# A change to a kernel

A Trainium2 kernel in raw Bass. Each change is traced through the code before it is run; then its result is given, and at the end why.

## The inputs

From the reference program:

~~~python
D_MODEL = 1024
BATCH = 1
SEQ = 256
DEPTH = 1
DEC_BATCH = 8
DEC_SEQ = 1
PAST_LEN = 2048
PAGE_SIZE = 128
CONV_DIM = D_MODEL
CONV_W = 3
HEAD_DIM = 64
N_HEADS = D_MODEL // HEAD_DIM
N_KV = max(N_HEADS // 8, 1)
GROUP = N_HEADS // N_KV
WINDOW = 128
ATTN_BLOCK = 128
ATTN_SCALE = HEAD_DIM ** -0.5
N_BUCKETS = 32
MAX_DISTANCE = 128
NEG_INF = -1e30
N_EXPERTS = 32
TOP_K = 4
D_EXPERT = D_MODEL
SWIGLU_ALPHA = 1.702
SWIGLU_LIMIT = 7.0
MOE_BLOCK = 128
EPS = 1e-5
IN_SPLITS = (CONV_DIM, CONV_DIM, CONV_DIM, N_HEADS * HEAD_DIM, N_KV * HEAD_DIM, N_KV * HEAD_DIM, D_MODEL, D_MODEL)
IN_DIM = sum(IN_SPLITS)
kernel_name = 'hybrid_shortconv_swa_moe_step'
_drawn_inputs = setup_inputs
def setup_inputs(seed: int = 0) -> dict:
    key = jax.random.key(seed)
    ks = jax.random.split(key, 24)
    def nrm(k, shape, s):
        return jax.random.normal(k, shape, jnp.float32) * s
    win_buf = min(WINDOW, PAST_LEN)
    return {
        'x_prompt': nrm(ks[0], (BATCH, SEQ, D_MODEL), 1.0),
        'x_sample': nrm(ks[1], (DEC_BATCH, DEC_SEQ, D_MODEL), 1.0),
        'state_conv': nrm(ks[2], (DEPTH, DEC_BATCH, CONV_W - 1, CONV_DIM), 1.0),
        'cache_k_win': nrm(ks[3], (DEPTH, DEC_BATCH, win_buf, N_KV, HEAD_DIM), 1.0),
        'cache_v_win': nrm(ks[4], (DEPTH, DEC_BATCH, win_buf, N_KV, HEAD_DIM), 1.0),
        'rel_bias': nrm(ks[5], (N_BUCKETS, N_HEADS), 0.5),
        'attn_norm_w': 1.0 + nrm(ks[6], (DEPTH, D_MODEL), 0.01),
        'w_in': nrm(ks[7], (DEPTH, D_MODEL, IN_DIM), D_MODEL ** -0.5),
        'conv_w': nrm(ks[8], (DEPTH, CONV_W, CONV_DIM), CONV_W ** -0.5),
        'q_norm_w': 1.0 + nrm(ks[9], (DEPTH, HEAD_DIM), 0.01),
        'k_norm_w': 1.0 + nrm(ks[10], (DEPTH, HEAD_DIM), 0.01),
        'sinks': nrm(ks[11], (DEPTH, N_HEADS), 0.5),
        'w_out': nrm(ks[12], (DEPTH, D_MODEL, D_MODEL), D_MODEL ** -0.5),
        'ffn_norm_w': 1.0 + nrm(ks[13], (DEPTH, D_MODEL), 0.01),
        'w_router': nrm(ks[14], (DEPTH, D_MODEL, N_EXPERTS), D_MODEL ** -0.5),
        'b_router': nrm(ks[15], (DEPTH, N_EXPERTS), 0.01),
        'w_up': nrm(ks[16], (DEPTH, N_EXPERTS, D_MODEL, 2 * D_EXPERT), D_MODEL ** -0.5),
        'b_up': nrm(ks[17], (DEPTH, N_EXPERTS, 2 * D_EXPERT), 0.01),
        'w_down': nrm(ks[18], (DEPTH, N_EXPERTS, D_EXPERT, D_MODEL), D_EXPERT ** -0.5),
        'b_down': nrm(ks[19], (DEPTH, N_EXPERTS, D_MODEL), 0.01),
    }
def setup_inputs(seed=0):
    import zlib
    import numpy as np
    out = dict(_drawn_inputs(seed))
    spreads = {}
    factors = {'q_norm_w': 8.0,
     'k_norm_w': 4.485,
     'sinks': 41.36,
     'b_up': 8.0,
     'b_down': 8.0,
     'b_router': 2.928}
    for name, (base, spread) in spreads.items():
        noise = np.random.default_rng([zlib.crc32(name.encode()), seed]).standard_normal(out[name].shape)
        drawn = base * np.exp(spread * noise) if base else spread * noise
        out[name] = __import__('jax').numpy.asarray(drawn.astype(out[name].dtype))
    for name, factor in factors.items():
        out[name] = (out[name] * factor).astype(out[name].dtype)
    return out
~~~

## The kernel

This version passes the check below. Parts that the changes do not touch are left out, as marked.

~~~python
from contextlib import ExitStack
import numpy as np
import concourse.bass as bass
from concourse import mybir
from concourse.alu_op_type import AluOpType as ALU
F32 = mybir.dt.float32
BF16 = mybir.dt.bfloat16
I32 = mybir.dt.int32
ACT = mybir.ActivationFunctionType
AX = mybir.AxisListType
D = 1024
SEQ, DEC = 256, 8
NT = SEQ + DEC
KT = D // 128
# ... lines 15 to 20 stand in the diff
EPS = 1e-5
NEG = -1e30
ALPHA, LIMIT = 1.702, 7.0
TOK = [(0, 128), (128, 128), (256, DEC)]
CAP = 64
PASSES = -(-NT // CAP)
PAIRS = NE // 2
# ... lines 28 to 32 left out
UP_CHUNKS, DOWN_CHUNKS = 4, 2
PAIR_CHUNKS = UP_CHUNKS + DOWN_CHUNKS
# ... lines 35 to 41 left out
ODD, EVEN = 0, -PAIR_CHUNKS
# ... lines 43 to 47 left out
def place(c):
    return (c + 3) % SLOTS
# ... lines 50 to 56 stand in the diff
    p = np.arange(128)
    c[:, C_ID:C_ID + 128] = np.eye(128)
    c[:, C_BLK:C_BLK + 128] = (p[:, None] // HD) == (p[None, :] // HD)
    c[:, C_TRI:C_TRI + 128] = p[:, None] < p[None, :]
    c[:, C_ONE:C_ONE + 128] = 1.0
    c[:, C_IOTA:C_IOTA + CAP + 1] = np.arange(CAP + 1)
    rel = np.arange(128)
    exact = NBUCKET // 2
    far = exact + (np.log(np.maximum(rel, 1).astype(np.float32) / np.float32(exact))
                   / np.float32(np.log(MAXDIST / exact)) * np.float32(NBUCKET - exact)).astype(np.int32)
# ... lines 67 to 74 stand in the diff
    groups = [("q", 0), ("q", 1), ("cg", 0), ("xin", 0), ("bg", 0), ("gc", 0),
              ("cg", 1), ("xin", 1), ("bg", 1), ("gc", 1), ("ga", 0), ("ga", 1)]
    for c, (kind, half) in enumerate(groups):
        tiles += [(kind, c + 1, j, 4 * half + j) for j in range(4)]
    return tiles
TILES = tile_list()
CHUNK_COL = {"q": QC, "cg": CG, "xin": XIN, "bg": BG, "gc": GC, "ga": GA}
UNITS = [(0, 0), (1, 0), (1, 4), (0, 4)]
# ... lines 83 to 91 left out
def plan():
    after = {n: [] for n in range(len(TILES))}
# ... lines 94 to 97 left out
    after[3].append(("square_in", 2))
    for j in range(1, 9, 2):
        after[j + 3] += [("squares", j), ("qknorm", j)]
        after[j + 4].append(("qknorm", j + 1))
        for d in (2, 3):
            if j + d < 9:
                after[j + 1 + d].append(("square_in", j + d))
# ... lines 105 to 119 stand in the diff
        after[39 + n].append(("split", n))
    steps = [("anorm", 0), ("s_cols", 0)]
    for n in range(len(TILES)):
        steps.append(("tile", n))
# ... lines 124 to 130 stand in the diff
BRANCH = [("out", (2, 0)), ("out", (0, 0)), ("x_cols", 0), ("rms", 2), ("out", (0, 1)), ("x_cols", 1), ("logits", 2),
          ("s_split", 0), ("out", (1, 0)), ("x_cols", 2), ("rms", 0), ("part", (0, 0, 5)), ("groups", 0), ("x_cols", 3),
# ... lines 133 to 139 stand in the diff
for _s in STEPS + BRANCH + [("x_turn", n) for n in range(4)]:
    _n += FILLS_OF.get(_s[0], 1)
    FILL[_s] = _n
PRE_FILLS = _n
# ... lines 144 to 158 left out
    def __init__(self, sem, base=0):
        self.sem, self.n = sem, base
# ... lines 161 to 163 left out
def build(nc, x_prompt, x_sample, state_conv, cache_k, cache_v, rel_bias, attn_norm_w, w_in, conv_w, q_norm_w,
          k_norm_w, sinks, w_out, ffn_norm_w, w_router, b_router, w_up, b_up, w_down, b_down, consts,
          y_prompt, y_sample, conv_prompt, k_prompt, v_prompt, conv_sample, k_sample, v_sample):
    with ExitStack() as ctx:
        def sb(name, shape, dt=F32):
            return ctx.enter_context(nc.sbuf_tensor(name, shape, dt))
        def sem(name):
            return ctx.enter_context(nc.semaphore(name))
        ring = sb("ring", [128, SLOTS, SLOT])
        x = sb("x", [128, 3, D])
        hn = sb("hn", [128, 3, D])
        cst = sb("cst", [128, C_N])
        rows = sb("rows", [128, 128])
        cols = sb("cols", [128, V_N])
        rb = sb("rb", [NBUCKET, NH])
# ... lines 179 to 192 stand in the diff
        flag = sb("flag", [1, 4], I32)
        AREA = 8 * NT * 4 + KT * (NT + 2) + 2 * NT + 3 * 2048
        area = sb("area", [128, AREA])
# ... lines 196 to 202 left out
        one = Area(0)
        hT = one.take(KT * NT).rearrange("p (k n) -> p k n", k=KT)
        yc = one.take(KT * NT).rearrange("p (k n) -> p k n", k=KT)
        ya = one.take(KT * NT).rearrange("p (k n) -> p k n", k=KT)
# ... lines 207 to 209 left out
        qT = one.take(KT * NT).rearrange("p (k n) -> p k n", k=KT)
        xw = qT
        rstd = tmp[:, 1, :]
        squares = [tmp[:, 0, :], tmp[:, 1, :], rt[:]]
        table = one.take(2048).rearrange("p (h s) -> p h s", h=8)
        prob = one.take(2048).rearrange("p (h s) -> p h s", h=8)
        probT = one.take(2048).rearrange("p (b h q) -> p b h q", b=2, h=8)
        hn_flat = hn[:].rearrange("p m d -> p (m d)")
        k_cache = ya.rearrange("p k n -> p (k n)")[:, 0:1024].rearrange("p (b f) -> p b f", b=DEC)
# ... lines 219 to 224 stand in the diff
        v_blocks = yc[:, 1, 0:SEQ]
        k_last, v_last = yc[:, 2, 0:128], yc[:, 2, 128:256]
        k_new, v_new = yc[:, 3, 0:32], yc[:, 3, 32:64]
        conv_blocks = hn[:, 1, 0:KT * 32]
        sprobT = sb("sprobT", [128, 128])
        stage = [hn[:, 0, :], conv_row[:]]
        xrow = conv_row
# ... lines 232 to 236 left out
        at = [BASE + n * SLOT for n in range(4)]
# ... lines 238 to 242 left out
        two = Area(at[2])
# ... lines 244 to 256 left out
        two.at = at[3]
# ... lines 258 to 292 left out
        t32 = sb("t32", [128, 3, NE])
        gate = sb("gate", [128, 3, NE])
        rank = sb("rank", [128, NE])
        top8 = sb("top8", [128, 3, 8])
        flag_f32 = sb("flag_f32", [1, 1])
# ... lines 298 to 309 stand in the diff
        consts_loaded = sem("consts_loaded")
        anorm_loaded = sem("anorm_loaded")
# ... lines 312 to 326 left out
        misc_full = sem("misc_full")
        misc_free = sem("misc_free")
# ... lines 329 to 344 left out
        sink_col_loaded = sem("sink_col_loaded")
        sq_ready = sem("sq_ready")
        qk_normed = sem("qk_normed")
# ... lines 348 to 353 stand in the diff
        v_moved = sem("v_moved")
        kv_stored = sem("kv_stored")
        blocks_turned = sem("blocks_turned")
# ... lines 357 to 361 left out
        staging_cleared = sem("staging_cleared")
        prob_moved = sem("prob_moved")
        probT_ready = sem("probT_ready")
        sexp_in = sem("sexp_in")
        sexp_done = sem("sexp_done")
        sprob_ready = sem("sprob_ready")
# ... lines 368 to 442 left out
        def _(sp):
# ... lines 444 to 538 left out
            for b in range(PAIR_CHUNKS):
                turn = PAIR_CHUNKS + b
# ... lines 541 to 556 left out
            for b in range(PAIR_CHUNKS):
                turn = 2 * PAIR_CHUNKS * (PAIRS // 2 - 1) + ODD + b
# ... lines 559 to 589 left out
            for q in (2, 3):
                f = slice(256 * q, 256 * q + 256)
                sp.dma_start(y_sample.rearrange("b t d -> (b t) d")[:, f],
                             sample_out[32 * q:32 * q + DEC, :]).then_inc(final_stored, 16)
# ... lines 594 to 604 left out
        def _(pool):
            pool.wait_ge(cleared, 1)
            for q in range(4):
# ... lines 608 to 614 stand in the diff
                                       [[128, 32], [32 * 128, 4 * DEC], [1, 32]])).then_inc(k_cache_loaded, 16)
            pool.dma_start(w_router_sb, w_router.rearrange("(k p) e -> p k e", p=128)).then_inc(wr_loaded, 16)
            pool.dma_start(brouter[:], bass.AP(b_router.tensor, b_router.offset, [[0, 128], [1, NE]])).then_inc(wr_loaded, 16)
            pool.dma_start(fnorm[:].rearrange("p (q r) -> p q r", r=ROWS),
                           ffn_norm_w.rearrange("(q p r) -> p q r", p=128, r=ROWS)).then_inc(fnorm_loaded, 16)
            pool.wait_ge(rev_stored, 16)
# ... lines 621 to 629 stand in the diff
            pool.dma_start(k_sample[0, :, 0:WIN - 1].rearrange("b s h d -> b (s h d)"),
                           cache_k[:, 1:WIN].rearrange("b s h d -> b (s h d)")).then_inc(stored, 16)
            pool.dma_start(v_sample[0, :, 0:WIN - 1].rearrange("b s h d -> b (s h d)"),
                           cache_v[:, 1:WIN].rearrange("b s h d -> b (s h d)")).then_inc(stored, 16)
            pool.wait_ge(blocks_turned, V_TURNED)
            pool.wait_ge(v_cache_loaded, 16)
            for q in range(4):
                pool.dma_start(v_cache[0:1, :, 32 * q:32 * q + 32], v_new[32 * q + 24:32 * q + 32]).then_inc(vnew_loaded, 16)
# ... lines 638 to 641 left out
            pool.wait_ge(blocks_turned, K_TURNED)
# ... lines 643 to 649 left out
            def move_blocks(u):
                pool.wait_ge(prob_ready, u + 1)
                if u:
                    pool.wait_ge(probT_ready, u)
                for b, qi, kj in moves(u):
                    dst = stage[b][32 * kj:32 * kj + 32].rearrange("p (h a c) -> p h a c", h=8, a=4)[:, :, qi]
                    src = prob[32 * qi:32 * qi + 32, :, 128 * b + 32 * kj:128 * b + 32 * kj + 32]
# ... lines 657 to 674 stand in the diff
                pool.dma_start(conv_prompt[0, 0].rearrange("j (t q r) -> q j t r", q=4, r=32)[q], old).then_inc(stored, 16)
                pool.dma_start(conv_sample[0, :, 1, :].rearrange("b (t q r) -> q b t r", q=4, r=32)[q], new).then_inc(stored, 16)
            pool.wait_ge(misc_free, FILL["values", 3])
            pool.wait_ge(bias_cast, SPLITS)
            for c in range(3):
                rows_ = slice(32 * c, 32 * c + 32)
                for q in range(4):
                    part = slice(32 * q, 32 * q + 32)
                    pool.dma_start(bias_up[rows_, 512 * q:512 * q + 512], up_parts[part, c]).then_inc(bias_moved, 16)
                    pool.dma_start(bias_down[rows_, 256 * q:256 * q + 256], down_parts[c][part]).then_inc(bias_moved, 16)
            pool.wait_ge(stored, 16 * 11)
        @block.scalar
        def _(act):
            act.dma_start(x[:, 1, 0:512], x_prompt[0, 128:256, 0:512]).then_inc(x_loaded[1][0], 16)
            act.dma_start(ident, consts[:, C_ID:C_ID + 128]).then_inc(ident_loaded, 16)
# ... lines 690 to 699 left out
            def raw_columns(h):
                act.wait_ge(x_halves, 2 * h + 2)
                for k in range(4):
                    o = 1024 + 512 * h + 128 * k
                    ins = nc.scalar.activation(xw[:, 4 * h + k, 128:256], pA[:, o:o + 128], ACT.Copy,
                                               scale=cols[:, V_ANORM + 4 * h + k:V_ANORM + 4 * h + k + 1])
                ins.then_inc(raw_act, 1)
            act.wait_ge(misc_free, FILL["anorm", 0])
            raw_columns(0)
            raw_columns(1)
            act.wait_ge(x_loaded[1][1], 16)
# ... lines 711 to 717 stand in the diff
            sigs = 0
            for what, a in STEPS:
                if what == "square_in":
                    act.wait_ge(tile_free_dve, 1 if a == 0 else a + 2)
                    if a >= 3:
                        act.wait_ge(qk_normed, a - 2)
                    src = kT if a == 0 else qT[:, a - 1, :]
                    nc.scalar.activation(squares[a % 3], src, ACT.Square).then_inc(sq_ready, 1)
                elif what == "qknorm":
                    act.wait_ge(misc_free, FILL["squares" if a else "square", a - (a + 1) % 2 if a else 0])
                    nc.scalar.activation(squares[a % 3], squares[a % 3], ACT.Sqrt).then_inc(rt_out, 1)
                elif what == "tile":
# ... lines 730 to 733 left out
                    elif kind in ("gc", "ga"):
# ... lines 735 to 737 left out
                        else:
                            act.wait_ge(qk_normed, 9)
# ... lines 740 to 742 left out
                elif what == "exp":
                    keys = WIN * (UNITS[a][0] + 1)
                    act.wait_ge(prob_biased, a + 1)
                    for h in range(8):
                        nc.scalar.activation(prob[:, h, 0:keys], prob[:, h, 0:keys], ACT.Exp,
                                             bias=stat[:, 16 + h:17 + h], accum_out=stat[:, 24 + h:25 + h])
                    nc.scalar.activation(stat[:, 32:40], stat[:, 32:40], ACT.Exp).then_inc(exp_done, 1)
                elif what == "split":
                    if a == 0:
                        act.wait_ge(bias_loaded, 16 * 8)
                        act.wait_ge(probT_ready, 3)
                    else:
# ... lines 755 to 764 stand in the diff
                    a, half = a
                    r = TOK[a][1]
# ... lines 767 to 770 left out
                    for h in ((0, 1) if a == 2 else (half,)):
# ... lines 772 to 774 left out
                        ins = nc.scalar.activation(hn[0:r, a, f], x[0:r, a, f], ACT.Square,
                                                   accum_out=stat[0:r, 2 * a + h:2 * a + h + 1])
                    if h == 1:
                        ins.then_inc(norm_sq, 1)
                elif what == "half":
# ... lines 780 to 782 left out
                    ins = nc.scalar.activation(hn[:, 1, f], x[:, 1, f], ACT.Square, accum_out=stat[:, 3 + a:4 + a])
# ... lines 784 to 793 left out
            for n, a in enumerate((2, 0, 1)):
                r = TOK[a][1]
                act.wait_ge(ex_in, n + 1)
                nc.scalar.activation(gate[0:r, a, :], lg[0:r, a, :], ACT.Exp,
                                     bias=stat[0:r, 52 + a:53 + a]).then_inc(ex_out, 1)
# ... lines 799 to 802 left out
            def hn_split(n):
                m, h = HN_HALVES[n]
                src = hn[:, m, 512 * h:512 * h + 512]
# ... lines 806 to 876 left out
        def _(dve):
            V = nc.vector
            step = Count(dve_step)
            def link(ins):
                ins.then_inc(dve_step, 1)
                dve.wait_ge(dve_step, step.next())
            misc = Count(misc_full)
            def misc_bank():
                n = misc.next()
                dve.wait_ge(misc_full, n)
                return pM[:, (n - 1) % 2, :]
# ... lines 888 to 895 left out
            def columns(n):
                m, k0, nk = COLS[n]
                t0, r = TOK[m]
                src = misc_bank()[:, 0:nk * r].rearrange("p (k n) -> p k n", k=nk)
# ... lines 900 to 910 left out
            for what, a in STEPS:
# ... lines 912 to 914 left out
                elif what == "s_cols":
                    weighted(0, KT, SEQ, DEC, misc_bank()[:, 0:KT * DEC]).then_inc(misc_free, 1)
# ... lines 917 to 919 left out
                    ins = squared(1)
# ... lines 921 to 925 left out
                    V.tensor_scalar(stat[:, 8:11], stat[:, 8:11], 1.0 / D, EPS, ALU.mult, ALU.add).then_inc(norm_in, 1)
                    dve.wait_ge(norm_rt, 1)
                    V.reciprocal(stat[:, 12:15], stat[:, 8:11]).then_inc(norm_inv, 1)
                elif what == "vectors":
                    V.tensor_copy(cols[:, V_FNORM:], misc_bank()[:, V_FNORM:V_N]).then_inc(misc_free, 1)
                    dve.wait_ge(misc_free, FILL["vectors", 0])
# ... lines 932 to 938 stand in the diff
                    if a == 0:
                        V.tensor_copy(rstd, misc_bank()[:, 0:NT]).then_inc(misc_free, 1)
                        dve.wait_ge(misc_free, FILL["rstd", 0])
                    if kind in ("k", "q", "v"):
                        dve.wait_ge(tile_full, a + 1)
                        dst = {"k": kT, "v": vT, "q": qT[:, t, :]}[kind]
                        if a < RAW_TILES:
                            V.tensor_tensor(dst, src, rstd, ALU.mult).then_inc(tile_free_dve, 1)
                        else:
                            V.tensor_copy(dst, src).then_inc(tile_free_dve, 1)
# ... lines 949 to 989 left out
                elif what == "square":
                    V.tensor_scalar(squares[0], misc_bank()[:, 0:NT], 1.0 / HD, EPS, ALU.mult, ALU.add).then_inc(misc_free, 1)
                elif what == "squares":
                    V.tensor_scalar(squares[a % 3], misc_bank()[:, 0:NT], 1.0 / HD, EPS, ALU.mult,
                                    ALU.add).then_inc(misc_free, 1)
                    b = misc_bank()
                    for h in range(2):
                        ins = V.tensor_scalar(squares[(a + 1) % 3][HD * h:HD * h + HD], b[HD - HD * h:2 * HD - HD * h, 0:NT],
                                              1.0 / HD, EPS, ALU.mult, ALU.add)
                    ins.then_inc(misc_free, 1)
                elif what == "qknorm":
                    rt_ = squares[a % 3]
                    dve.wait_ge(rt_out, a + 1)
                    link(V.reciprocal(rt_, rt_))
                    dst, w = (kT, V_KN) if a == 0 else (qT[:, a - 1, :], V_QN)
                    ins = V.scalar_tensor_tensor(out=dst, in0=dst, scalar=cols[:, w:w + 1], in1=rt_,
                                                 op0=ALU.mult, op1=ALU.mult)
                    if a == 0:
# ... lines 1008 to 1013 stand in the diff
                    V.transpose(v_new, vT[:, NT - 32:NT]).then_inc(blocks_turned, 1)
                elif what == "k_rows":
                    dve.wait_ge(qk_normed, 1)
                    V.transpose(k_last, kT[:, 128:256])
                    V.transpose(k_new, kT[:, NT - 32:NT]).then_inc(blocks_turned, 1)
                elif what == "state_cols":
                    dve.wait_ge(state_loaded, 16 * 4)
# ... lines 1021 to 1031 stand in the diff
                    link(V.transpose(k_cacheT.rearrange("p b s -> p (b s)"), k_cache.rearrange("p b f -> p (b f)")))
                    V.tensor_copy(k_cacheT[:, :, 0], kT[:, SEQ:NT]).then_inc(blocks_turned, 1)
                elif what == "bias":
                    q, t0 = UNITS[a]
                    keys = WIN * (q + 1)
# ... lines 1037 to 1040 left out
                    for kv in range(NKV):
                        ins = V.scalar_tensor_tensor(
# ... lines 1043 to 1047 left out
                elif what == "peak":
                    q, t0 = UNITS[a]
                    keys = WIN * (q + 1)
# ... lines 1051 to 1059 left out
                elif what == "norm":
                    keys = WIN * (UNITS[a][0] + 1)
# ... lines 1062 to 1064 left out
                    for h in range(8):
                        ins = V.tensor_scalar(prob[:, h, 0:keys], prob[:, h, 0:keys], stat[:, 40 + h:41 + h], None,
                                              ALU.mult)
                    ins.then_inc(prob_ready, 1)
                elif what == "turn":
                    dve.wait_ge(prob_moved, MOVED[a])
                    for b in range(UNITS[a][0] + 1):
                        ins = V.transpose(probT[:, b].rearrange("p h q -> p (h q)"), stage[b])
                    ins.then_inc(probT_ready, 1)
                elif what == "values":
                    q, t0 = UNITS[a]
                    b = misc_bank()
                    dst = ya[:].rearrange("p (kv j) n -> p kv j n", kv=NKV)
# ... lines 1078 to 1106 stand in the diff
                    V.tensor_tensor(raw_down, raw_down, down_parts[a], ALU.subtract).then_inc(bias_left, 1)
                elif what == "conv_rows":
                    V.transpose(conv_blocks.rearrange("p (t r) -> p t r", r=32),
                                cx[:, :, SEQ - 22:SEQ + 2 + DEC]).then_inc(blocks_turned, 1)
            V.tensor_copy(count_w.rearrange("p a n -> p (a n)"), cst[:, C_TRI:C_TRI + 256])
            dve.wait_ge(wr_loaded, 32)
            for k in range(KT):
                ins = V.tensor_scalar(w_router_sb[:, k, :], w_router_sb[:, k, :],
                                      cols[:, V_FNORM + k:V_FNORM + k + 1], None, ALU.mult)
            ins.then_inc(wr_ready, 1)
            def select(i):
                return V.tensor_copy(sel[0:96], cst[0:96, C_SEL:C_SEL + NE + 2][:, bass.ds(i * 2, 2)].unsqueeze(2)
                                     .to_broadcast([96, 2, CAP])).then_inc(sel_ready, 1)
# ... lines 1120 to 1124 left out
            for what, a in BRANCH:
                if what == "out":
                    a, half = a
                    r = TOK[a][1]
                    for h in ((0, 1) if a == 2 else (half,)):
# ... lines 1130 to 1139 left out
                        for j in range(4):
                            ins = V.tensor_tensor(xs, pB[32 * j:32 * j + DEC, h, :], xs, ALU.add)
# ... lines 1142 to 1180 left out
                elif what == "count":
# ... lines 1182 to 1188 left out
                    if a == 0:
# ... lines 1190 to 1192 left out
                        for j in range(3):
                            ins = V.tensor_scalar(s_pos[32 * j:32 * j + DEC, 0:NE], t32[0:DEC, 2, :], -1.0, None, ALU.add)
# ... lines 1195 to 1266 left out
                def link(ins):
                    nonlocal n
                    n += 1
                    ins.then_inc(dve_step, 1)
                    dve.wait_ge(dve_step, LINKS * g + (step0 + n))
# ... lines 1272 to 1422 left out
        def _(pe):
            fills = Count(misc_full)
            def misc_bank():
                if fills.n >= 2:
                    pe.wait_ge(misc_free, fills.n - 1)
                return pM[:, (fills.next() - 1) % 2, :]
            def matmul(out, w, m, start=True, stop=True):
                return pe.matmul(out, w, m, start=start, stop=stop, skip_group_check=True)
            def tr(out, src):
                return pe.transpose(out, src, ident[0:src.shape[0], 0:src.shape[0]])
# ... lines 1433 to 1445 left out
            for what, a in STEPS:
# ... lines 1447 to 1511 left out
                elif what == "square":
# ... lines 1513 to 1516 left out
                    matmul(b[:, 0:NT], cst[:, C_BLK:C_BLK + 128], squares[0]).then_inc(misc_full, 1)
                elif what == "squares":
                    b = [misc_bank(), misc_bank()]
                    pe.wait_ge(sq_ready, a + 2)
                    for h in range(2):
                        s = slice(HD * h, HD * h + HD)
                        for i in range(2):
                            c = HD * (h ^ i)
# ... lines 1525 to 1537 stand in the diff
                    pe.wait_ge(qk_normed, 9 if t0 else 5)
                    if a:
                        pe.wait_ge(prob_biased, a)
                    for t in range(4):
                        for kv in range(NKV):
                            s = slice(HD * kv, HD * kv + HD)
# ... lines 1544 to 1547 left out
                elif what == "values":
# ... lines 1549 to 1552 left out
                    for kv in range(NKV):
                        for b in range(q + 1):
                            for odd in range(2):
                                mm = matmul(o[HD * odd:HD * odd + HD, 256 * kv:256 * kv + 256],
                                            v_row[:, b + 1 - q, HD * kv:HD * kv + HD],
                                            probT[:, b, 4 * kv + odd:4 * kv + 4:2, :],
                                            start=(b == 0), stop=(b == q))
# ... lines 1560 to 1593 stand in the diff
            def out_part(a, n, k0, k1):
                w = ring[:, place(W_IN_CHUNKS + n), :].rearrange("p (k n) -> p k n", k=KT)
# ... lines 1596 to 2052 left out
def kernel(**inputs):
# ... lines 2054 to 2061 left out
        args.append(ap[0] if name in _BY_LAYER else ap)
    arrays["in_consts"] = constants()
    args.append(nc.dram_tensor("in_consts", (128, C_N), F32, kind="ExternalInput").ap())
    for n, shape in enumerate(_OUTS):
        args.append(nc.dram_tensor(f"out_{n}", shape, F32, kind="ExternalOutput").ap())
# ... lines 2067 to 2069 left out
~~~

## The check

Each version is built for the chip and then run in the instruction-level simulator with its race detector on. The run must end, and the outputs must be finite and agree with the reference within bounds. A version can fail by a data race, a semaphore race, a deadlock, NaN or inf, wrong values, a read of memory that it has not written, or a refusal by the build. The simulator fills memory that was never written with NaN and refuses most reads of bytes that still belong to an earlier tile. The race detector takes semaphore waits and drains, with what follows from them, as order. Queue order serves between TensorE's matmuls and transposes, except in the row-tile case below; on another engine it does not order a compute instruction's write after an earlier compute instruction's read, whatever the distance. It also counts as data races, when nothing orders them, two engines on one PSUM bank and 32-partition quadrant, reads included; two matmuls from different row tiles of one tiling mode into one bank and quadrant; and two Pool instructions in which different Q7 cores both read or both write the same 16 partitions, the cores being counted from each operand's start partition. A wait on an engine's compute instruction covers its earlier compute instructions. Most reads of SBUF or PSUM bytes last written under another tensor's name are refused, padding included.

## Change 1, to the kernel above

~~~diff
--- before.py
+++ after.py
@@ -15,6 +15,7 @@
 HD, NKV, GROUP = 64, 2, 8
 NH = NKV * GROUP
 WIN = 128
+REV = 4 * WIN + 1
 NBUCKET, MAXDIST = 32, 128
 NE, TOPK = 32, 4
 FF = 1024
@@ -50,7 +51,7 @@
 def filled(c):
     return sum(32 * (n > 0) for n in range(c + 1) if n % SLOTS == c % SLOTS)
 XIN, BG, CG, QC, KC_, VC_, GC, GA = 0, 1024, 2048, 3072, 4096, 4224, 4352, 5376
-C_ID, C_IOTA, C_SEL, C_BLK, C_TRI, C_ONE, C_BUCKET, C_HEAD, C_N = 0, 128, 193, 227, 355, 483, 611, 739, 867
+C_ID, C_IOTA, C_SEL, C_BLK, C_TRI, C_ONE, C_BUCKET, C_N = 0, 128, 193, 227, 355, 483, 611, 739
 V_ANORM, V_FNORM, V_CONV, V_QN, V_KN, V_N = 0, 8, 16, 40, 41, 42
 def constants():
     c = np.zeros((128, C_N), np.float32)
@@ -67,8 +68,6 @@
     bucket = np.where(rel < exact, rel, np.minimum(far, NBUCKET - 1))
     c[0:NBUCKET, C_BUCKET:C_BUCKET + 128] = bucket[None, :] == np.arange(NBUCKET)[:, None]
     c[:, C_SEL:C_SEL + NE + 2] = (p[:, None] % NE) == np.arange(NE + 2)[None, :] % NE
-    head = (p // 64) * GROUP + p % GROUP
-    c[0:NH, C_HEAD:C_HEAD + 128] = head[None, :] == np.arange(NH)[:, None]
     return c
 def tile_list():
     tiles = [("k", 0, 0, 0), ("v", 0, 1, 0)]
@@ -105,15 +104,14 @@
     after[3].append(("v_rows", 0))
     after[5].append(("k_rows", 0))
     after[5].append(("state_cols", 0))
-    after[7].append(("sample_table", 0))
     after[7].append(("cache_cols", 0))
     for n in range(len(TILES)):
         for what in ("turn", "scores", "bias", "peak", "exp", "norm", "values"):
             for u, at in enumerate(UNIT_STEPS):
                 if at[("scores", "bias", "peak", "exp", "norm", "turn", "values").index(what)] == n:
                     after[n].append((what, u))
-    for n, what, part in ((15, "s_scores", 0), (16, "s_bias", 0), (18, "s_norm", 0),
-                          (21, "s_turn", 0), (24, "s_values", 0), (31, "s_values", 1)):
+    for n, what, part in ((15, "s_scores", 0), (16, "s_exp", 0), (18, "s_norm", 0),
+                          (21, "s_turn", 0), (24, "s_values", 0)):
         after[n].append((what, part))
     after[36].append(("conv_rows", 0))
     for n in range(SPLITS):
@@ -124,7 +122,7 @@
         steps += after[n]
     return steps
 STEPS = plan()
-V_TURNED, K_TURNED, CACHE_TURNED, CONV_TURNED = 1, 2, 3, 4
+V_TURNED, K_TURNED, CACHE_TURNED, QUERIES_MOVED, CONV_TURNED = 1, 2, 3, 4, 5
 TURNS = [(0, 0), (1, 0), (0, 1), (1, 1)]
 RAW_TILES = 2
 COLS = [(2, 0, 8), (0, 0, 4), (0, 4, 4), (1, 0, 4), (1, 4, 2), (1, 6, 2)]
@@ -133,7 +131,7 @@
           ("logits", 0), ("part", (0, 5, KT)), ("half", 0), ("part", (1, 0, 3)), ("count", 0), ("part", (1, 3, 6)),
           ("x_cols", 4), ("part", (1, 6, KT)), ("half", 1), ("ahead", 1), ("x_cols", 5), ("rms", 1), ("logits", 1),
           ("gather", 1), ("count", 1), ("gather", 2)]
-FILLS_OF = {"half": 0, "tile": 0, "square_in": 0, "split": 0, "qknorm": 0, "scores": 0, "bias": 0, "exp": 0, "norm": 0, "turn": 0, "peak": 0, "s_norm": 0, "out": 0, "rms": 0,
+FILLS_OF = {"half": 0, "tile": 0, "square_in": 0, "split": 0, "qknorm": 0, "scores": 0, "bias": 0, "exp": 0, "norm": 0, "turn": 0, "peak": 0, "s_norm": 0, "s_exp": 0, "out": 0, "rms": 0,
             "v_rows": 0, "k_rows": 0, "state_cols": 0, "cache_cols": 0, "conv_rows": 0,
             "s_split": 0, "part": 0, "ahead": 0, "gather": 0, "s_scores": 2, "squares": 2}
 FILL, _n = {}, 0
@@ -179,14 +177,11 @@
         brouter = sb("brouter", [128, NE])
         fnorm = sb("fnorm", [128, KT])
         sink = sb("sink", [128, NKV, GROUP])
-        sink_col = sb("sink_col", [NH, 1])
-        ssink = sb("ssink", [128, 1])
         conv_row = sb("conv_row", [128, D])
         state_c = sb("state_c", [128, KT, DEC, 2])
         keys = sb("keys", [128, 1024])
         v_row = keys[:, 0:384].rearrange("p (m f) -> p m f", m=3)
         kR = keys[:, 640:896]
-        sprob = keys[:, 896:1024]
         tmp = sb("tmp", [128, 2, NT])
         rt = sb("rt", [128, NT])
         stat = sb("stat", [128, 64])
@@ -219,6 +214,10 @@
         v_cache = hn_flat[:, 1024:2048].rearrange("p (b f) -> p b f", b=DEC)
         k_cacheT = hn_flat[:, 2048:3072].rearrange("p (b s) -> p b s", b=DEC)
         stab = sb("stab", [128, WIN])
+        s_table = conv_row[:, 512:512 + NKV * (WIN + 1)].rearrange("p (kv s) -> p kv s", kv=NKV)
+        s_q = conv_row[:, 772:836].rearrange("p (m r) -> p m r", m=2)
+        s_prob = hn[:, 2, 0:512].rearrange("p (kv m s) -> p kv m s", kv=NKV, m=2)
+        s_probT = hn[:, 2, 512:1024].rearrange("p (kv m r) -> p kv m r", kv=NKV, m=2)
         state_rows = conv_row[:, 0:KT * 32]
         state_blocks = conv_row[:, KT * 32:2 * KT * 32]
         vR = yc[:, 0, 0:SEQ]
@@ -298,12 +297,14 @@
         zeros = table.rearrange("p h s -> p (h s)")[:, 0:256].bitcast(BF16)
         rev_sb = prob.rearrange("p h s -> p (h s)")[0:NH, 0:3 * WIN]
         rev_down = prob.rearrange("p h s -> p (h s)")[0:NH, 3 * WIN:4 * WIN]
+        rev_sink = prob.rearrange("p h s -> p (h s)")[0:NH, 4 * WIN:REV]
+        rev_all = prob.rearrange("p h s -> p (h s)")[0:NH, 0:REV]
         ident = cst[:, C_ID:C_ID + 128]
         pA = ctx.enter_context(nc.psum_tensor("pA", [128, 2048], F32))
         pB = ctx.enter_context(nc.psum_tensor("pB", [128, 2, 512], F32))
         pM = ctx.enter_context(nc.psum_tensor("pM", [128, 2, 512], F32))
         early_sig = pM[:, (PRE_FILLS + 1) % 2, :]
-        rev_dram = nc.dram_tensor("rev_scratch", (NH, 3 * WIN), F32, kind="Internal")
+        rev_dram = nc.dram_tensor("rev_scratch", (NH, REV), F32, kind="Internal")
         x_loaded = [[sem(f"x_loaded{m}{h}") for h in range(2)] for m in range(2)]
         x_sample_loaded = sem("x_sample_loaded")
         ident_loaded = sem("ident_loaded")
@@ -348,6 +349,7 @@
         rt_out = sem("rt_out")
         rev_stored = sem("rev_stored")
         table_loaded = sem("table_loaded")
+        s_table_loaded = sem("s_table_loaded")
         k_cache_loaded = sem("k_cache_loaded")
         v_cache_loaded = sem("v_cache_loaded")
         vnew_loaded = sem("vnew_loaded")
@@ -608,7 +610,8 @@
                 pool.dma_start(state_rows[32 * q:32 * q + 2 * DEC].rearrange("p (t r) -> p t r", r=32),
                                state_conv.rearrange("b j (t q r) -> q (b j) t r", q=4, r=32)[q]).then_inc(state_loaded, 16)
             pool.wait_ge(misc_free, FILL["bias_table", 0])
-            pool.dma_start(rev_dram[:, :], rev_sb).then_inc(rev_stored, 16)
+            pool.wait_ge(sink_col_loaded, 16)
+            pool.dma_start(rev_dram[:, :], rev_all).then_inc(rev_stored, 16)
             for q in range(4):
                 pool.dma_start(k_cache[32 * q:32 * q + 32].rearrange("p b (a r) -> p (b a) r", r=32),
                                bass.AP(cache_k.tensor, cache_k.offset + 32 * q,
@@ -621,9 +624,13 @@
             def load_table(t0):
                 for kv in range(NKV):
                     h0 = kv * GROUP + t0
-                    src = bass.AP(rev_dram, h0 * 3 * WIN, [[1, 128], [3 * WIN, 4], [1, 2 * WIN]])
+                    src = bass.AP(rev_dram, h0 * REV, [[1, 128], [REV, 4], [1, 2 * WIN]])
                     pool.dma_start(table[:, 4 * kv:4 * kv + 4, :], src).then_inc(table_loaded, 16)
             load_table(0)
+            for kv in range(NKV):
+                for g in range(4):
+                    src = bass.AP(rev_dram, kv * GROUP * REV + 3 * WIN, [[REV, GROUP], [0, 4], [1, WIN + 1]])
+                    pool.dma_start(s_table[32 * g:32 * g + 32, kv, :], src).then_inc(s_table_loaded, 16)
             pool.wait_ge(norm_in, 1)
             pool.dma_start(v_cache, cache_v.rearrange("b s h d -> s b (h d)")).then_inc(v_cache_loaded, 16)
             pool.dma_start(conv_sample[0, :, 0, :], state_conv[:, 1, :]).then_inc(stored, 16)
@@ -657,18 +664,20 @@
                     pool.dma_start(dst, src).then_inc(prob_moved, 16)
             pool.wait_ge(norm_in, 1)
             nc.gpsimd.memset(stage[0], 0.0).then_inc(staging_cleared, 1)
-            pool.wait_ge(blocks_turned, CACHE_TURNED)
+            pool.wait_ge(staging_cleared, 1)
+            move_blocks(0)
+            pool.wait_ge(sexp_in, 1)
             nc.gpsimd.memset(stage[1], 0.0).then_inc(staging_cleared, 1)
             pool.wait_ge(staging_cleared, 2)
-            move_blocks(0)
             pool.wait_ge(prob_biased, 2)
             load_table(4)
-            pool.wait_ge(misc_free, FILL["s_scores", 0])
+            move_blocks(1)
+            pool.wait_ge(misc_free, FILL["s_values", 0])
             for q in range(4):
                 pool.dma_start(raw_up[32 * q:32 * q + 32], b_up[:, 512 * q:512 * q + 512]).then_inc(bias_loaded, 16)
                 pool.dma_start(raw_down[32 * q:32 * q + 32], b_down[:, 256 * q:256 * q + 256]).then_inc(bias_loaded, 16)
-            for u in (1, 2, 3):
-                move_blocks(u)
+            move_blocks(2)
+            move_blocks(3)
             pool.wait_ge(blocks_turned, CONV_TURNED)
             for q in range(4):
                 old, new = (conv_blocks[32 * q + a:32 * q + b].rearrange("p (t r) -> p t r", r=32) for a, b in ((22, 24), (24, 32)))
@@ -711,7 +720,7 @@
             nc.scalar.activation(hn[:, 1, 512:D], x[:, 1, 512:D], ACT.Square, accum_out=stat[:, 4:5]).then_inc(norm_sq, 1)
             act.wait_ge(norm_in, 1)
             nc.scalar.activation(stat[:, 8:11], stat[:, 8:11], ACT.Sqrt).then_inc(norm_rt, 1)
-            act.dma_start(sink_col[:], sinks.rearrange("(h a) -> h a", a=1)).then_inc(sink_col_loaded, 16)
+            act.dma_start(rev_sink, sinks.rearrange("(h a) -> h a", a=1)).then_inc(sink_col_loaded, 16)
             for kv in range(NKV):
                 act.dma_start(sink[:, kv, :],
                               bass.AP(sinks.tensor, sinks.offset + kv * GROUP, [[0, 128], [1, GROUP]])).then_inc(sink_loaded, 16)
@@ -755,10 +764,12 @@
                         act.wait_ge(bias_left, a)
                     nc.scalar.activation(up_parts[:, a], raw_up, ACT.Copy)
                     nc.scalar.activation(down_parts[a], raw_down, ACT.Copy).then_inc(bias_cast, 1)
-                elif what == "s_bias":
+                elif what == "s_exp":
                     act.wait_ge(sexp_in, 1)
-                    nc.scalar.activation(sprob[:], sprob[:], ACT.Exp, bias=stat[:, 48:49], accum_out=stat[:, 49:50])
-                    nc.scalar.activation(stat[:, 50:51], stat[:, 50:51], ACT.Exp).then_inc(sexp_done, 1)
+                    for r in range(4):
+                        row = s_prob[:, r // 2, r % 2]
+                        nc.scalar.activation(row, row, ACT.Exp, bias=stat[:, 48 + r:49 + r], accum_out=stat[:, 52 + r:53 + r])
+                    nc.scalar.activation(stat[:, 56:60], stat[:, 56:60], ACT.Exp).then_inc(sexp_done, 1)
             halves = norms = 0
             for what, a in BRANCH:
                 if what == "out":
@@ -932,7 +943,8 @@
                 elif what == "bias_table":
                     b = misc_bank()
                     link(V.tensor_copy(rev_sb[:, WIN - 1:2 * WIN - 1], b[0:NH, 0:128]))
-                    V.tensor_copy(rev_down, rev_sb[:, 2 * WIN - 2:WIN - 2:-1]).then_inc(misc_free, 1)
+                    V.tensor_copy(rev_down[:, 0:1], rev_sb[:, WIN - 1:WIN])
+                    V.tensor_copy(rev_down[:, 1:WIN], rev_sb[:, 2 * WIN - 2:WIN - 1:-1]).then_inc(misc_free, 1)
                 elif what == "tile":
                     kind, _, _, t = TILES[a]
                     src = pB[:, a % 2, 0:NT]
@@ -1008,6 +1020,10 @@
                         link(ins)
                         ins = V.tensor_copy(kR[:], kT[:, 0:SEQ][:, ::-1])
                     ins.then_inc(qk_normed, 1)
+                    if a == KT:
+                        dve.wait_ge(qk_normed, KT + 1)
+                        V.tensor_copy(s_q.rearrange("p m (h n) -> p m h n", h=KT),
+                                      qT[:, :, SEQ:].rearrange("p h (m n) -> p m h n", m=2)).then_inc(blocks_turned, 1)
                 elif what == "v_rows":
                     V.transpose(v_blocks, vR)
                     V.transpose(v_last, vT[:, 128:256])
@@ -1021,11 +1037,6 @@
                     link(V.transpose(state_blocks, state_rows))
                     V.tensor_copy(state_c[:].rearrange("p k b j -> p k (b j)"),
                                   state_blocks.rearrange("p (k s) -> p k s", k=KT)[:, :, 0:2 * DEC])
-                elif what == "sample_table":
-                    b = misc_bank()
-                    V.tensor_copy(stab[:, 1:WIN], b[:, 0:WIN - 1])
-                    V.tensor_copy(stab[:, 0:1], b[:, WIN - 1:WIN])
-                    V.tensor_copy(ssink[:], b[:, 128:129]).then_inc(misc_free, 1)
                 elif what == "cache_cols":
                     dve.wait_ge(k_cache_loaded, 16 * 4)
                     dve.wait_ge(qk_normed, 1)
@@ -1078,29 +1089,35 @@
                     V.tensor_copy(dst[:, :, t0 // 2:t0 // 2 + 2, 128 * q:128 * q + 128],
                                   b.rearrange("p (kv j n) -> p kv j n", kv=NKV, j=2)).then_inc(misc_free, 1)
                 elif what == "s_scores":
+                    dve.wait_ge(s_table_loaded, 16 * 8)
                     for kv in range(NKV):
-                        V.tensor_copy(sprobT[:, 64 * kv:64 * kv + 64], misc_bank()[:, 0:64]).then_inc(misc_free, 1)
-                elif what == "s_bias":
-                    b = misc_bank()
-                    dve.wait_ge(misc_free, FILL["sample_table", 0])
-                    V.scalar_tensor_tensor(out=sprob[:], in0=b[:, 0:128], scalar=HD ** -0.5, in1=stab[:],
-                                           op0=ALU.mult, op1=ALU.add).then_inc(misc_free, 1)
+                        V.scalar_tensor_tensor(out=s_prob[:, kv], in0=misc_bank()[:, 0:2 * WIN].rearrange("p (m s) -> p m s", m=2),
+                                               scalar=HD ** -0.5,
+                                               in1=s_table[:, kv, 0:WIN].unsqueeze(1).to_broadcast([128, 2, WIN]),
+                                               op0=ALU.mult, op1=ALU.add).then_inc(misc_free, 1)
                     dve.wait_ge(misc_free, misc.n)
-                    link(V.tensor_reduce(stat[:, 48:49], sprob[:], AX.X, ALU.max))
-                    link(V.tensor_tensor(stat[:, 48:49], stat[:, 48:49], ssink[:], ALU.max))
-                    link(V.tensor_scalar(stat[:, 48:49], stat[:, 48:49], -1.0, None, ALU.mult))
-                    V.tensor_tensor(stat[:, 50:51], stat[:, 48:49], ssink[:], ALU.add).then_inc(sexp_in, 1)
+                    m = stat[:, 48:52].rearrange("p (kv m) -> p kv m", kv=NKV)
+                    sinks_ = s_table[:, :, WIN:WIN + 1].to_broadcast([128, NKV, 2])
+                    link(V.tensor_reduce(stat[:, 48:52], s_prob.rearrange("p kv m s -> p (kv m) s"), AX.X, ALU.max))
+                    link(V.tensor_tensor(m, m, sinks_, ALU.max))
+                    link(V.tensor_scalar(stat[:, 48:52], stat[:, 48:52], -1.0, None, ALU.mult))
+                    V.tensor_tensor(stat[:, 56:60].rearrange("p (kv m) -> p kv m", kv=NKV), m, sinks_, ALU.add).then_inc(sexp_in, 1)
                 elif what == "s_norm":
                     dve.wait_ge(sexp_done, 1)
-                    link(V.tensor_tensor(stat[:, 49:50], stat[:, 49:50], stat[:, 50:51], ALU.add))
-                    link(V.reciprocal(stat[:, 51:52], stat[:, 49:50]))
-                    V.tensor_scalar(sprob[:], sprob[:], stat[:, 51:52], None, ALU.mult).then_inc(sprob_ready, 1)
+                    link(V.tensor_tensor(stat[:, 52:56], stat[:, 52:56], stat[:, 56:60], ALU.add))
+                    link(V.reciprocal(stat[:, 52:56], stat[:, 52:56]))
+                    rows_ = s_prob.rearrange("p kv m s -> p (kv m) s")
+                    V.tensor_tensor(rows_, rows_, stat[:, 52:56].unsqueeze(2).to_broadcast([128, 4, WIN]),
+                                    ALU.mult).then_inc(sprob_ready, 1)
                 elif what == "s_turn":
-                    V.tensor_copy(sprobT[:], misc_bank()[:, 0:128]).then_inc(misc_free, 1)
+                    V.tensor_copy(s_probT.rearrange("p kv m r -> p (kv m r)"), misc_bank()).then_inc(misc_free, 1)
                 elif what == "s_values":
                     b = misc_bank()
-                    V.tensor_copy(ya[:, :, SEQ + 4 * a:SEQ + 4 * a + 4].rearrange("p t b -> p b t"),
-                                  b[:, 0:32].rearrange("p (b t) -> p b t", b=4)).then_inc(misc_free, 1)
+                    for kv in range(NKV):
+                        src = b[HD * kv:HD * kv + HD, 0:64].rearrange("p (n j o) -> p o j n", j=4, o=2)
+                        for odd in range(2):
+                            ins = V.tensor_copy(ya[HD * odd:HD * odd + HD, 4 * kv:4 * kv + 4, SEQ:], src[:, odd])
+                    ins.then_inc(misc_free, 1)
                 elif what == "split" and a < SPLITS - 1:
                     dve.wait_ge(bias_cast, a + 1)
                     V.tensor_tensor(raw_up, raw_up, up_parts[:, a], ALU.subtract)
@@ -1525,13 +1542,6 @@
                             mm = matmul(b[i][c:c + HD, 0:NT], cst[s, C_ONE:C_ONE + HD], squares[(a + i) % 3][s])
                             if h:
                                 mm.then_inc(misc_full, 1)
-                elif what == "sample_table":
-                    b = misc_bank()
-                    pe.wait_ge(misc_free, FILL["bias_table", 0])
-                    pe.wait_ge(sink_col_loaded, 16)
-                    heads = cst[0:NH, C_HEAD:C_HEAD + 128]
-                    matmul(b[:, 0:128], heads, rev_down)
-                    matmul(b[:, 128:129], heads, sink_col[:]).then_inc(misc_full, 1)
                 elif what == "scores":
                     q, t0 = UNITS[a]
                     keys = WIN * (q + 1)
@@ -1560,34 +1570,30 @@
                     mm.then_inc(misc_full, 1)
                 elif what == "s_scores":
                     banks = [misc_bank() for kv in range(NKV)]
-                    pe.wait_ge(qk_normed, 9)
-                    pe.wait_ge(blocks_turned, CACHE_TURNED)
-                    for n in range(DEC):
-                        for kv in range(NKV):
-                            s = slice(HD * kv, HD * kv + HD)
-                            mm = matmul(banks[kv][:, 8 * n:8 * n + 8], k_cacheT[s, n, :], qT[s, :, SEQ + n])
-                            if n == DEC - 1:
-                                mm.then_inc(misc_full, 1)
-                elif what == "s_bias":
-                    b = misc_bank()
-                    pe.wait_ge(misc_free, fills.n - 1)
-                    tr(b[:, 0:128], sprobT[:]).then_inc(misc_full, 1)
+                    pe.wait_ge(blocks_turned, QUERIES_MOVED)
+                    for m in range(2):
+                        for g in range(4):
+                            for kv in range(NKV):
+                                s = slice(HD * kv, HD * kv + HD)
+                                mm = matmul(banks[kv][32 * g:32 * g + 32, WIN * m:WIN * m + WIN], s_q[s, m], k_cacheT[s, 4 * m + g, :])
+                                if m == 1 and g == 3:
+                                    mm.then_inc(misc_full, 1)
                 elif what == "s_turn":
                     b = misc_bank()
                     pe.wait_ge(sprob_ready, 1)
-                    tr(b[:, 0:128], sprob[:]).then_inc(misc_full, 1)
+                    for r in range(4):
+                        mm = tr(b[:, 128 * r:128 * r + 128], s_prob[:, r // 2, r % 2])
+                    mm.then_inc(misc_full, 1)
                 elif what == "s_values":
                     b = misc_bank()
                     pe.wait_ge(misc_free, fills.n - 1)
                     pe.wait_ge(v_cache_loaded, 16)
                     pe.wait_ge(vnew_loaded, 16 * 4)
-                    for n in range(4 * a, 4 * a + 4):
+                    for n in range(DEC):
+                        g = n % 4
                         for kv in range(NKV):
-                            for odd in range(2):
-                                o = 64 * kv + 8 * n
-                                c = 8 * (n % 4) + 4 * kv
-                                mm = matmul(b[HD * odd:HD * odd + HD, c:c + 4],
-                                            v_cache[:, n, HD * kv:HD * kv + HD], sprobT[:, o + odd:o + 8:2])
+                            mm = matmul(b[HD * kv:HD * kv + HD, 8 * n:8 * n + 8], v_cache[:, n, HD * kv:HD * kv + HD],
+                                        s_probT[:, kv, n // 4, 33 * g:32 * g + 32:4])
                     mm.then_inc(misc_full, 1)
             pe.wait_ge(probT_ready, len(UNITS))
             pe.wait_ge(tile_free_act, ACT_TILES[len(TILES)])
~~~

### Trace

1. Hunks in order.
- `REV = 513` is added. `C_HEAD` and its constant go, so `C_N` is 739.
- Plan: `sample_table` and `s_values` part 1 go, `s_bias` becomes `s_exp`. `blocks_turned` gains value 4 and conv becomes 5. `FILLS_OF` gets `s_exp: 0`.
- Buffers: `sink_col`, `ssink`, `sprob` go. `s_table` is conv_row 512:770, `s_q` conv_row 772:836, `s_prob` hn[2] 0:512, `s_probT` hn[2] 512:1024.
- `rev_sink` is prob column 512, `rev_all` is 0:513, and rev_dram is (16, 513). The semaphore `s_table_loaded` is new.
- Pool: wait on `sink_col_loaded`, eight s_table DMAs, staging and moves reordered, bias loads gated on `s_values`.
- ACT: sink DMA target and a four-row exp. DVE: rev_down, s_q copy, s_scores to s_values. PE: sample_table removed; s_scores, s_turn and s_values rewritten.

2. rev_down. Before, it held rev_sb[254..127] = b[127]..b[0], and `stab` rotated that so stab[0]=b[0] and stab[j]=b[128-j]. Now `rev_down[:, 0:1]` takes rev_sb[127]=b[0], and `2 * WIN - 2:WIN - 1:-1` gives indices 254..128, 127 elements, b[127]..b[1]. These are the same values. rev_sb is linked before both reads, and misc_free on the second copy covers the first.

3. rev_dram. Row h holds 384 columns of rev_sb, 128 of rev_down and one sink. `load_table` reaches column 127+255=382 of a row, inside rev_sb. The sink column is written by the ACT DMA under the name area, and pool waits `sink_col_loaded` 16 before storing. Could that wait close a cycle? ACT issues the DMA after `norm_in`, which DVE raises before the tiles. Of the DVE waits on pool loads printed here, those for state and k_cache stand at steps 5 and 7. No cycle shows. Later writes to prob (bias, unit 0) come after the table load, which pool issues after `rev_stored`.

4. s_table DMA. Source [[513,8],[0,4],[1,129]] has 32*129 elements; the destination is 32 partitions of 129. The shapes differ, [8,4,129] against [32,129]. Is that refused? The passing v_cache DMA pairs [1,8,32] with [8,32], so shape equality is not demanded. Each side's pattern is separate, and the destination steps partitions only in dim 0. A repeated source is allowed by the Trainium skill (DMA page). Row 32g+4h+n' gets head h. Eight DMAs give 128, which is what `16 * 8` waits for.

5. conv_row lifetimes. State rows and blocks occupy 0:512; s_table ends at 770 and s_q starts at 772, so they are disjoint. Pool waited `cleared` before any of these loads. The memset of stage[1] overwrites all 1024 columns. Its wait is `sexp_in` 1, raised by the last DVE instruction that reads `sinks_`. DVE also waited both misc_full values of s_scores, so PE has finished with s_q, and the state copy is earlier on DVE. The memset is ordered.

6. s_q. At a=8, DVE waits qk_normed 9, the ninth increment, then copies. Column is 4h+n of half m. The source has three free dims, within the ISA's 4-D layout. blocks_turned runs: v_rows step 3 is 1, k_rows step 5 is 2, cache_cols step 7 is 3, qknorm 8 at step 11 is 4, conv_rows step 36 is 5. All come from DVE, so 4 covers the cache turn.

7. s_scores on PE. Output rows 32g:32g+32, columns 128m:128m+128. Row 32g+4h+g pairs sample 4m+g with its own cache; the other rows are finite surplus. kv=0 works in rows 0-63 and bank 0 of the pair, kv=1 in rows 64-127 and the other bank, so no two row tiles meet in one bank. Each matmul is its own group; m=1's start clears bits, not the data of m=0. A 64-row by 32-column tile: positions 0/64 and 0/32/64/96 match the start rules in the Trainium skill (TensorE page).

8. s_prob lies over k_cacheT samples 0-3. Does DVE write while PE reads? The kv=0 increment is on (m=1,g=3,kv=0). After it only (1,3,kv=1) remains, reading sample 7, columns 896:1024. s_prob[:,0] writes 0:256. MATMULs complete in program order, so samples 0 and 1 are done. kv=1 writes 256:512 after the last increment. s_probT at 512:1024 is written only after the transposes. No overlap in time.

9. Softmax. Row (kv,m) is s_prob index r. Reduction, max with sink, negation are each linked; stat 56:60 takes sink minus max. ACT exp uses bias 48+r and accumulates to 52+r; sexp_done on the last covers all. DVE links the add and reciprocal. The BRANCH use of stat 52+a comes later, and DVE passed sexp_done before it. The scalar_tensor_tensor has one PSUM input, and every two-SBUF-input operation starts at partition 0.

10. s_turn and s_values. Four 128-column transposes fill one 512-column bank in (kv m r) order. `33 * g:32 * g + 32:4` for g=0 is 0..28, for g=1 33..61, for g=3 99..127: eight heads each. Output column is 8n+h. DVE splits h=2j+o into ya[64·o, 4kv+j, SEQ+n], as the old odd/even matmuls did. `fills.n - 1` covers the s_turn copy. The k_cache under ya was consumed at step 7.

11. Fill count: sample_table, s_bias and s_values 1 drop three, on PE and DVE alike. `early_sig` uses PRE_FILLS, so it follows the parity. Unprinted lines holding a removed key cannot be checked.

12. Pool order. `move_blocks(0)` uses stage[0] only, since unit 0 has q=0, and waits staging 1. move_blocks(1) follows `sexp_in` (DVE step 15). In the old order it followed the s_scores fills at 15, so turn 1 already stood after that step. Bias of unit 2 overwrites the single prob buffer, so it must follow move 1, hence step 15 as well; the later load_table(4) adds no cycle.

13. move_blocks(2) now waits for s_values at step 24. A turn or values of unit 2 placed before 24 would deadlock. UNIT_STEPS is left out. One printed bound is that split 0, at step 39, waits probT_ready 3, so turn 2 precedes it; nothing printed puts it before 24. Open, with no fault shown.

14. Bias loads reuse a region whose old guard was s_scores, the last reader of k_cacheT. The new guard, misc_free for s_values, follows PE's last read of s_probT and v_cache. conv_blocks at step 36 follows too.

15. No certain fault is found. The riskiest access is s_prob over k_cacheT, closed by `mm.then_inc(misc_full, 1)` at m=1, g=3. The residual risk is the unprinted unit schedule against step 24. The forecast is a pass.

Verdict before the run: it passes the check (chance of passing: 82 in 100).

### Result

The version passed the check.

## Why change 1 passed

A near version failed with a data race:

~~~text
PsumBankConflict: PSUM bank conflict (core 0): PE WRITE(pM) and the earlier PE WRITE(pM) both use PSUM bank 6, partitions 0-31, and nothing orders them: the earlier instruction is PE instruction #260 and engine PE is only synchronized with PE instructions through #243. PSUM collision: two Tensor Engine matmuls from different row tiles (stationary operands at SBUF partitions 0 and 64, tiling mode 64x32) write the same PSUM bank quadrant (partitions 0-31 and 0-31) without ordering. The PE array runs different row tiles of one tiling mode concurrently; on trn2 this is NRT error 1004 (PSUM_COLLISION) at 4 or more fp32 columns per matmul and silently wrong sums at 1-2 columns.
[cut]
~~~

From that version to this one:

~~~diff
--- before.py
+++ after.py
@@ -134,5 +134,5 @@
 FILLS_OF = {"half": 0, "tile": 0, "square_in": 0, "split": 0, "qknorm": 0, "scores": 0, "bias": 0, "exp": 0, "norm": 0, "turn": 0, "peak": 0, "s_norm": 0, "s_exp": 0, "out": 0, "rms": 0,
             "v_rows": 0, "k_rows": 0, "state_cols": 0, "cache_cols": 0, "conv_rows": 0,
-            "s_split": 0, "part": 0, "ahead": 0, "gather": 0, "squares": 2}
+            "s_split": 0, "part": 0, "ahead": 0, "gather": 0, "s_scores": 2, "squares": 2}
 FILL, _n = {}, 0
 for _s in STEPS + BRANCH + [("x_turn", n) for n in range(4)]:
@@ -1090,12 +1090,10 @@
                                   b.rearrange("p (kv j n) -> p kv j n", kv=NKV, j=2)).then_inc(misc_free, 1)
                 elif what == "s_scores":
-                    b = misc_bank()
                     dve.wait_ge(s_table_loaded, 16 * 8)
-                    scores_ = b.rearrange("p (kv m s) -> p kv m s", kv=NKV, m=2)
                     for kv in range(NKV):
-                        ins = V.scalar_tensor_tensor(out=s_prob[:, kv], in0=scores_[:, kv], scalar=HD ** -0.5,
-                                                     in1=s_table[:, kv, 0:WIN].unsqueeze(1).to_broadcast([128, 2, WIN]),
-                                                     op0=ALU.mult, op1=ALU.add)
-                    ins.then_inc(misc_free, 1)
+                        V.scalar_tensor_tensor(out=s_prob[:, kv], in0=misc_bank()[:, 0:2 * WIN].rearrange("p (m s) -> p m s", m=2),
+                                               scalar=HD ** -0.5,
+                                               in1=s_table[:, kv, 0:WIN].unsqueeze(1).to_broadcast([128, 2, WIN]),
+                                               op0=ALU.mult, op1=ALU.add).then_inc(misc_free, 1)
                     dve.wait_ge(misc_free, misc.n)
                     m = stat[:, 48:52].rearrange("p (kv m) -> p kv m", kv=NKV)
@@ -1572,5 +1570,5 @@
                     mm.then_inc(misc_full, 1)
                 elif what == "s_scores":
-                    b = misc_bank()
+                    banks = [misc_bank() for kv in range(NKV)]
                     pe.wait_ge(blocks_turned, QUERIES_MOVED)
                     for m in range(2):
@@ -1578,7 +1576,7 @@
                             for kv in range(NKV):
                                 s = slice(HD * kv, HD * kv + HD)
-                                o = WIN * (2 * kv + m)
-                                mm = matmul(b[32 * g:32 * g + 32, o:o + WIN], s_q[s, m], k_cacheT[s, 4 * m + g, :])
-                    mm.then_inc(misc_full, 1)
+                                mm = matmul(banks[kv][32 * g:32 * g + 32, WIN * m:WIN * m + WIN], s_q[s, m], k_cacheT[s, 4 * m + g, :])
+                                if m == 1 and g == 3:
+                                    mm.then_inc(misc_full, 1)
                 elif what == "s_turn":
                     b = misc_bank()
~~~

The easiest place to break is the PE `s_scores` loop. Contraction slices `s_q[s, m]` and `k_cacheT[s, 4 * m + g, :]` start at partition 0 for kv 0 and 64 for kv 1, giving two row tiles. For each g, both write output partitions `32 * g:32 * g + 32`. The line `banks = [misc_bank() for kv in range(NKV)]`, with the `banks[kv]` output, sends them to different PSUM banks.

The near version took one `b = misc_bank()` and separated kv only by column, `o = WIN * (2 * kv + m)`. Its message names that pattern: stationary operands at partitions 0 and 64, tiling mode 64x32, both writing bank 6, partitions 0-31. Disjoint columns do not help. The rule, stated by the check, the message and the Trainium skill (PSUM page), is per bank and quadrant, and queue order does not cover different row tiles of one tiling mode.

The bookkeeping follows: `"s_scores": 2` in `FILLS_OF`, one `misc_full` increment per kv at m 1, g 3, and one DVE `misc_free` per bank. The second read waits for the kv 1 matmul. `s_values` may share one bank, because its contraction spans all 128 partitions and kv only picks output partitions.

On a chip. No chip run of this version is shown, and a pass in the simulator leaves that open.

The trace in hindsight. The forecast was right. Step 7 decided it: kv 0 and kv 1 come from different row tiles and go to different banks, which is exactly what the near version lacked. Step 15 ranked `s_prob` over `k_cacheT` as riskier; step 8 closes that soundly, since only sample 7 at columns 896:1024 is still being read when `s_prob[:, 0]` writes 0:256.



Step 13 left open whether unit 2's turn precedes `s_values` at step 24, because `UNIT_STEPS` is not printed; the pass settles that no deadlock arises. It also settles step 4's shape doubt and step 11's unprinted keys. Step 14 rested on the unprinted placement of `raw_up` and `raw_down`.

To carry over. When matmuls contract over partition slices starting at 0 and 64 and write the same 32 output partitions, check that each row tile has its own PSUM bank or an ordering between them; disjoint columns are not enough. Then recount the fills and the semaphore increments per bank.
